# A change to a kernel

A Trainium2 kernel in Tile for eight cores. Each change is traced through the code before it is run; then its result is given, and at the end why.

## The inputs

From the reference program:

~~~python
D_MODEL = 1024
BATCH = 1
SEQ = 1024
DEPTH = 1
GRID_W = 64
CTX_LEN = 256
D_MIX = D_MODEL
ML_HEADS = 4
ML_HEAD_DIM = 128
ML_WIDTH = ML_HEADS * ML_HEAD_DIM
HG_HEADS = 4
HG_HEAD_DIM = 128
HG_WIDTH = HG_HEADS * HG_HEAD_DIM
ML_COLS = 4 * ML_WIDTH + 4 * ML_HEADS
HG_COLS = 5 * HG_WIDTH
IN_COLS = ML_COLS + HG_COLS
CONV_W = 3
D_FF = 2816
ML_CHUNK = 64
HG_CHUNK = 32
N_MOD = 6
EPS = 1e-6
kernel_name = "hybrid_mlstm_hgrn2_convffn_prefix_block"
F32 = jnp.float32
_drawn_inputs = setup_float32
def setup_float32(seed: int = 0) -> dict:
    key = jax.random.key(0)
    ks = jax.random.split(key, 24)
    nrm = lambda k, shape, s: jax.random.normal(k, shape, F32) * s
    L, D = DEPTH, D_MODEL
    gate_b = jnp.concatenate([
        nrm(ks[8], (L, ML_HEADS), 0.1),
        jnp.linspace(3.0, 6.0, ML_HEADS, dtype=F32)[None] + nrm(ks[9], (L, ML_HEADS), 0.1),
        nrm(ks[10], (L, ML_HEADS), 0.1),
        jnp.linspace(3.0, 6.0, ML_HEADS, dtype=F32)[None] + nrm(ks[11], (L, ML_HEADS), 0.1)], axis=-1)
    return {
        "x": nrm(ks[0], (BATCH, SEQ, D), 1.0),
        "c": nrm(ks[1], (BATCH, D), 1.0),
        "ctx": nrm(ks[2], (BATCH, CTX_LEN, D), 1.0),
        "c_ctx": nrm(ks[3], (D,), 1.0),
        "w_mod": nrm(ks[4], (L, D, N_MOD * D), D ** -0.5),
        "b_mod": nrm(ks[5], (L, N_MOD * D), 0.02),
        "norm1_w": 1.0 + nrm(ks[6], (L, D), 0.05),
        "w_in": nrm(ks[7], (L, D, IN_COLS), D ** -0.5),
        "mlstm_gate_b": gate_b,
        "mlstm_conv_w": nrm(ks[12], (L, CONV_W, CONV_W, 2 * ML_WIDTH), 1.0 / CONV_W),
        "mlstm_norm_w": 1.0 + nrm(ks[13], (L, ML_WIDTH), 0.05),
        "hgrn_lb_logits": nrm(ks[14], (2, L + 1, HG_WIDTH), 0.1),
        "hgrn_norm_w": 1.0 + nrm(ks[15], (L, HG_WIDTH), 0.05),
        "w_out": nrm(ks[16], (L, D_MIX, D), D_MIX ** -0.5),
        "norm2_w": 1.0 + nrm(ks[17], (L, D), 0.05),
        "w_up": nrm(ks[18], (L, D, 2 * D_FF), D ** -0.5),
        "ffn_conv_w": nrm(ks[19], (L, CONV_W, CONV_W, 2 * D_FF), 1.0 / CONV_W),
        "w_down": nrm(ks[20], (L, D_FF, D), D_FF ** -0.5),
        "final_norm_w": 1.0 + nrm(ks[21], (D,), 0.05),
    }
def setup_float32(seed=0):
    import zlib
    import numpy as np
    out = dict(_drawn_inputs(seed))
    spreads = {}
    factors = {'ctx': 3.131,
     'norm1_w': 2.676,
     'mlstm_norm_w': 13.486,
     'hgrn_lb_logits': 8.0,
     'hgrn_norm_w': 3.017,
     'norm2_w': 4.051}
    for name, (base, spread) in spreads.items():
        noise = np.random.default_rng([zlib.crc32(name.encode()), seed]).standard_normal(out[name].shape)
        drawn = base * np.exp(spread * noise) if base else spread * noise
        out[name] = __import__('jax').numpy.asarray(drawn.astype(out[name].dtype))
    for name, factor in factors.items():
        out[name] = (out[name] * factor).astype(out[name].dtype)
    return out
def setup_inputs():
    return {k: jnp.asarray(v).astype(jnp.bfloat16) for k, v in setup_float32(0).items()}
~~~

## The kernel

This version passes the check below. Parts that the changes do not touch are left out, as marked.

~~~python
import math
from concourse import mybir
import concourse.bass as bass
from concourse.kernels.custom_comms.operand import DstId, remote_transfer
from concourse.libnrt import PhysicalAddress, get_dma_mask_from_physical, logical_to_physical_core_id
BF = mybir.dt.bfloat16
F32 = mybir.dt.float32
U8 = mybir.dt.uint8
AF = mybir.ActivationFunctionType
ALU = mybir.AluOpType
AX = mybir.AxisListType
G = [list(range(8))]
EPS = 1e-6
LNS = math.log(128.0 ** -0.5)
SC = 128.0 ** -0.5
def input_shard_spec():
    return {}
def kernel(tc, ins, outs):
    nc = tc.nc
    pid = nc.partition_id()
    head = pid % 4
    typ = pid // 4
    def a2a(dst, src, pat):
        with tc.collective(replica_groups=G, shared_outs=[dst], sems=1) as cc:
            inc = cc.remote_dma_broadcast_einops(dst, src, remote_sem=cc.sems[0], rearrange=pat)
            cc.wait_inc(cc.sems[0], inc, acquire=[dst])
    def ag(dst, src, pat):
        with tc.collective(replica_groups=G, shared_outs=[dst], sems=1) as cc:
            inc = cc.remote_dma_broadcast_einops(dst, src, remote_sem=cc.sems[0], repeat=pat)
            cc.wait_inc(cc.sems[0], inc, acquire=[dst])
    def multi(pairs, kind, pat):
        with tc.collective(replica_groups=G, shared_outs=[d for d, _ in pairs], sems=len(pairs)) as cc:
            incs = [cc.remote_dma_broadcast_einops(d, s_, remote_sem=cc.sems[i], **{kind: pat}) for i, (d, s_) in enumerate(pairs)]
            for i, (d, _) in enumerate(pairs):
                cc.wait_inc(cc.sems[i], incs[i], acquire=[d])
# ... lines 36 to 48 left out
    def after(later, first):
        tc.add_manual_dep(later.ins, first.ins.name, mybir.DependencyInfo(mybir.DependencyClass.Sync, mybir.DependencyReason.DATA), reason="load order")
    mm = nc.tensor.matmul
    act = nc.scalar.activation
    V = nc.vector
    P = nc.gpsimd
    PE, ACT, DVE, POOL = mybir.EngineType.PE, mybir.EngineType.Activation, mybir.EngineType.DVE, mybir.EngineType.Pool
    LNEXP, SILU, EXP = "natural_log_exp_and_others", "silu_and_others", "exp_and_others"
    def table(name):
        nc.scalar.preload_act_table_set(name)
# ... lines 59 to 64 left out
    with es:
# ... lines 66 to 68 left out
        def ps(shape, dt=F32):
            return psp.tile(shape, dt, tag="ps", name="ps")
        def sb(shape, dt, name, tag=None):
            return pool.tile(shape, dt, name=name, tag=tag or name)
        def asel(out, in_, pattern, base, cm, op=ALU.is_ge, fill=0.0):
            P.affine_select(out=out, in_=in_, pattern=pattern, base=base, channel_multiplier=cm, compare_op=op, fill=fill)
# ... lines 75 to 107 left out
        HT = sb([128, 2, 8, 512], BF, "HT")
# ... lines 109 to 124 left out
        with tc.manual_schedule(engines={PE, ACT, DVE}):
# ... lines 126 to 158 left out
            for q in range(4):
                for i in range(2):
                    dt = 2 * q + i
                    o_ = snd[:, q // 2, 256 * (q % 2) + 128 * i:256 * (q % 2) + 128 * i + 128]
                    if q % 2 == 0:
                        act(out=o_, in_=pst[q][:, i, :], func=AF.Identity, scale=am[:, dt, 0:1], bias=mod1[:, dt, 0:1])
                    else:
                        V.tensor_scalar(out=o_, in0=pst[q][:, i, :], scalar1=am[:, dt, 0:1], scalar2=mod1[:, dt, 0:1], op0=ALU.mult, op1=ALU.add)
# ... lines 167 to 169 left out
        after(nc.sync.dma_start(out=wA[:, :, 0:128], in_=w_in[:, :, bass.ds(offA, 128)]), imod)
        after(nc.sync.dma_start(out=wA[:, :, 128:144], in_=w_in[:, :, 2048:2064]), imod)
# ... lines 172 to 201 left out
        mod2 = modg2[:].rearrange("p r j -> p (r j)")
        def mod2_mv():
            psm2 = ps([128, 4])
            for j in range(4):
                for k in range(8):
                    mm(psm2[:, j:j + 1], wmod2[:, k, j * 128:(j + 1) * 128], sc[:, 0, k:k + 1], start=(k == 0), stop=(k == 7))
            V.tensor_tensor(out=modl2[:], in0=psm2[:], in1=cols[:, 16:20], op=ALU.add)
        xT = sb([128, 8, 128], BF, "xT", tag="snd")
        def pre_tr(copy):
            pxt = ps([128, 8, 128], BF)
            for dt in range(8):
                nc.tensor.transpose(pxt[:, dt, :], xa[:, 128 * dt:128 * dt + 128], idb[:])
            copy(out=xT[:], in_=pxt[:])
            pf = ps([128, 2, 3, 10], BF)
            for ab in range(2):
                for j in range(3):
                    n_ = 128 if j < 2 else 96
                    nc.tensor.transpose(pf[0:n_, ab, j, 0:9], frow[:, ab, 128 * j:128 * j + n_], idb[0:9, 0:9])
            copy(out=fcw[:, :, 0:2], in_=pf[:, :, 0:2, 0:9])
            copy(out=fcw[0:96, :, 2], in_=pf[0:96, :, 2, 0:9])
# ... lines 222 to 227 left out
        def lat(p, h, i):
            return HT[:, p, 4 * h:4 * h + 4, 128 * i:128 * i + 128]
        def proj_ctx(w, evac):
            pc = ps([128, 8, 32])
            for k in range(8):
                mm(pc[:], w(k), HTc[:, k], start=(k == 0), stop=(k == 7))
            evac(pc[:].rearrange("p a b -> p (a b)"), -1)
        def proj_half(w, h, evac):
            pl = ps([128, 4, 128])
            for k in range(8):
                mm(pl[:], w(k), lat(k // 4, h, k % 4), start=(k == 0), stop=(k == 7))
            evac(pl[:].rearrange("p a b -> p (a b)"), h)
        def proj(w, with_ctx, evac):
            pl = [ps([128, 4, 128]) for _ in range(2)]
            for p in range(2):
                for h in range(2):
                    for i in range(4):
                        k = 4 * p + i
                        mm(pl[h][:], w(k), lat(p, h, i), start=(k == 0), stop=(k == 7))
            for h in range(2):
                evac(pl[h][:].rearrange("p a b -> p (a b)"), h)
            if with_ctx:
                proj_ctx(w, evac)
        def tokproj(w, c, n):
            pv = ps([128, n])
            for k in range(8):
                if c < 2:
                    lh = HTc[:, k, 4 * c:4 * c + 4, :].rearrange("p a b -> p (a b)")
                else:
                    lh = HT[:, k // 4, c - 2, 128 * (k % 4):128 * (k % 4) + 128]
                mm(pv[:], lh, w[:, k, 0:n], start=(k == 0), stop=(k == 7))
            return pv
        def seg(h):
            return slice(0, 256) if h < 0 else slice(256 + 512 * h, 768 + 512 * h)
        def finish(hs, gw, scale, lnsc):
            n = len(hs)
            l0 = hs[0][0]
            hss = pool.tile([128, n], F32, name="hss", bufs=3)
            jk = pool.tile([128, 128], BF, name="jk", bufs=2)
            mx = pool.tile([128, n, 128], BF, name="mx", bufs=3)
            for i, (_, h_) in enumerate(hs):
                act(out=jk[:], in_=h_, func=AF.Square, scale=scale, accum_out=hss[:, i:i + 1])
            act(out=hss[:], in_=hss[:], func=AF.Ln, scale=1.0 / 128, bias=epst[:])
            if lnsc is None:
                act(out=hss[:], in_=hss[:], func=AF.Exp, scale=-0.5)
            else:
                act(out=hss[:], in_=hss[:], func=AF.Exp, scale=-0.5, bias=lnsc)
            for i, (l, h_) in enumerate(hs):
                V.scalar_tensor_tensor(out=mx[:, i, :], in0=h_, scalar=hss[:, i:i + 1], in1=gw[:, l, :], op0=ALU.mult, op1=ALU.mult)
            def transpose():
                pt = ps([128, n, 128], BF)
                for i in range(n):
                    nc.tensor.transpose(pt[:, i, :], mx[:, i, :], idb[:])
                V.tensor_copy(out=sout[:, l0:l0 + n, :], in_=pt[:])
            return transpose
        def border(t, rows_, cols_):
            P.memset(t[:, 0:1, :], 0.0)
            P.memset(t[:, rows_ - 1:rows_, :], 0.0)
            P.memset(t[:, :, 0:1], 0.0)
            P.memset(t[:, :, cols_ - 1:cols_], 0.0)
        def mlstm():
# ... lines 289 to 309 left out
            PT = (3, 4, 5, 7, 2)
            dg = sb([128, 2, 5, 128], BF, "dg")
            table(LNEXP)
            gt = sb([128, 10, 16], F32, "gt")
            def evv(pv, c):
                V.tensor_tensor(out=gt[:, c, :], in0=pv[:, 128:144], in1=gb[:], op=ALU.add)
                act(out=vall[:, c, 0:128], in_=pv[:, 0:128], func=AF.Copy)
            pvs = [ps([128, 144]) for _ in range(6)]
            for p in range(2):
# ... lines 319 to 333 left out
            for t_, o_ in ((fg, 4), (ig, 0)):
                V.tensor_copy(out=t_[:, 0, :].unsqueeze(2), in_=gt[:, :, bass.ds(o_ + head, 1)])
                V.tensor_copy(out=t_[:, 1, 1::-1].unsqueeze(2), in_=gt[:, 0:2, bass.ds(8 + o_ + head, 1)])
                V.tensor_copy(out=t_[:, 1, 9:1:-1].unsqueeze(2), in_=gt[:, 2:10, bass.ds(8 + o_ + head, 1)])
            def evpad(pad):
                def f(p, h):
                    if h < 0:
                        act(out=cpad[:, 1:257], in_=p, func=AF.Copy)
                    else:
                        act(out=pad[:, 1 + 8 * h:9 + 8 * h, 1:65], in_=p.rearrange("p (a b) -> p a b", b=64), func=AF.Copy)
                return f
            qT = sb([128, 1024], BF, "qT")
            kT = sb([128, 1280], BF, "kT")
            ac = [sb([128, 16, 64], F32, f"ac{i}") for i in range(2)]
            pad2 = (kpad, qpad)
            w9 = lambda i, t: cwc[:, i, t:t + 1]
            vw = lambda i, t: pad2[i][:, t // 3:t // 3 + 16, t % 3:t % 3 + 64]
            def cbegin(i, ts):
                P.tensor_scalar(out=ac[i][:], in0=vw(i, 0), scalar1=w9(i, 0), scalar2=0.0, op0=ALU.mult, op1=ALU.add)
                for t in ts:
                    b_ = base.tile([128, 16, 64], F32, name="acb", tag="wmod1") if t == 2 else sb([128, 16, 64], F32, "acb2")
                    act(out=b_[:], in_=vw(i, t), func=AF.Copy, scale=w9(i, t))
                    P.tensor_tensor(out=ac[i][:], in0=ac[i][:], in1=b_[:], op=ALU.add)
            def ctaps(i, ts):
                for t in ts:
                    if i == 0 and t == 0:
                        V.tensor_scalar(out=ac[i][:], in0=vw(i, t), scalar1=w9(i, t), scalar2=None, op0=ALU.mult)
                        continue
                    V.scalar_tensor_tensor(out=ac[i][:], in0=vw(i, t), scalar=w9(i, t), in1=ac[i][:], op0=ALU.mult, op1=ALU.add)
            pcx = {}
            def conv(i, h):
                if h < 0:
                    pck = ps([128, 256])
                    for t in range(3):
                        mm(pck[:], dg[:, 0, t, :], cpad[:, t:t + 256], start=(t == 0), stop=(t == 2))
                    pcx[0, -1] = pck
                    return
                pcv = ps([128, 8, 64])
                for ti, t in enumerate(PT[0:5 - i]):
                    dy, dx = t // 3, t % 3
                    mm(pcv[:], dg[:, i, ti, :], pad2[i][:, 8 * h + dy:8 * h + dy + 8, dx:dx + 64], start=(ti == 0), stop=(ti == 4 - i))
                pcx[i, h] = pcv
            def ctotal(i, h):
                a_ = ac[i][:, 8 * h:8 * h + 8]
                V.tensor_tensor(out=a_, in0=pcx[i, h][:], in1=a_, op=ALU.add)
                o = kT[:, 256 + 512 * h:768 + 512 * h] if i == 0 else qT[:, 512 * h:512 * h + 512]
                act(out=o, in_=a_.rearrange("p a b -> p (a b)"), func=AF.Silu)
            def col(d, l):
                return l + 2 if d == 0 else 9 - l
            nf = sb([128, 2, 10], F32, "nf")
            V.tensor_scalar(out=nf[:], in0=fg[:], scalar1=-1.0, scalar2=0.0, op0=ALU.mult, op1=ALU.max)
            af = sb([128, 2, 10], F32, "af")
            V.scalar_tensor_tensor(out=af[:], in0=fg[:], scalar=-1.0, in1=fg[:], op0=ALU.mult, op1=ALU.min)
            act(out=af[:], in_=af[:], func=AF.Exp)
            act(out=af[:], in_=af[:], func=AF.Ln, bias=1.0)
            wk, wq = (lambda k: wB[:, k, 0:128]), (lambda k: wB[:, k, 128:256])
            proj_half(wk, 0, evpad(kpad))
            lf = sb([128, 2, 10], F32, "lf")
# ... lines 392 to 431 left out
            M = sb([10, 2, 128], F32, "M")
            V.tensor_tensor(out=M[:], in0=ml[:], in1=ex[:].unsqueeze(2).to_broadcast([10, 2, 128]), op=ALU.max)
            ME = sb([128, 2, 11], F32, "ME")
            V.tensor_copy(out=ME[:].rearrange("p a b -> p (a b)"), in_=pe[:, 0:22])
            ws = sb([128, 2, 10], F32, "ws")
            V.tensor_sub(out=ws[:], in0=gc[:], in1=ME[:, :, 1:11])
            act(out=ws[:], in_=ws[:], func=AF.Exp)
            dec = sb([128, 2, 10], F32, "dec")
            V.tensor_sub(out=dec[:], in0=ME[:, :, 0:10], in1=ME[:, :, 1:11])
            act(out=dec[:], in_=dec[:], func=AF.Exp)
            MEs = sb([128, 2, 10], F32, "MEs")
            V.tensor_scalar(out=MEs[:], in0=ME[:, :, 0:10], scalar1=LNS, scalar2=None, op0=ALU.add)
            gs = sb([128, 2, 10], F32, "gs")
            V.tensor_scalar(out=gs[:], in0=gc[:], scalar1=LNS, scalar2=None, op0=ALU.add)
            GM = sb([128, 2, 8, 128], F32, "GM")
            for h in range(2):
                for d in range(2):
                    c0 = col(d, 4 * h)
                    cs_ = slice(c0, c0 + 4) if d == 0 else slice(c0, c0 - 4, -1)
                    P.tensor_tensor(out=GM[:, d, 4 * h:4 * h + 4], in0=mneg[:, d:d + 1, :].to_broadcast([128, 4, 128]), in1=gs[:, d, cs_].unsqueeze(2).to_broadcast([128, 4, 128]), op=ALU.subtract)
            pm = ps([128, 2, 10])
            for d in range(2):
# ... lines 454 to 458 left out
            V.tensor_tensor(out=emm[:], in0=pm[:], in1=bc[:], op=ALU.add)
            act(out=emm[:], in_=emm[:], func=AF.Exp, scale=-1.0)
            table(SILU)
            act(out=kT[:, 0:256], in_=pcx[0, -1][:], func=AF.Silu)
# ... lines 463 to 470 left out
            W = sb([128, 2, 8, 128], BF, "W")
            tho = sb([128, 8, 128], F32, "tho")
            def oproj(h):
                pv = ps([128, 4, 128])
                for i in range(4):
                    for k in range(8):
                        mm(pv[:, i, :], HT[:, k // 4, 4 * h + i, 128 * (k % 4):128 * (k % 4) + 128], wA[:, k, 144:272], start=(k == 0), stop=(k == 7))
                return lambda: act(out=tho[:, 4 * h:4 * h + 4, :], in_=pv[:], func=AF.Tanh, scale=0.5)
            def mask(d, h):
                h4 = slice(4 * h, 4 * h + 4)
                pM = ps([128, 4, 128])
                for i in range(4):
                    c_ = col(d, 4 * h + i)
                    mm(pM[:, i, :], Mt[:, d, c_:c_ + 1].to_broadcast([128, 128]), idf[:], start=True, stop=True)
                V.tensor_tensor(out=GM[:, d, h4], in0=pM[:], in1=GM[:, d, h4], op=ALU.add)
                act(out=W[:, d, h4, :], in_=GM[:, d, h4], func=AF.Exp, scale=-1.0)
                for i in range(4):
                    c_ = col(d, 4 * h + i)
                    act(out=wi[:, d, 4 * h + i, :], in_=pM[:, i, :], func=AF.Exp, scale=-1.0, bias=MEs[:, d, c_:c_ + 1])
            kw = sb([128, 2, 10, 128], BF, "kw")
            pk = [ps([128, 8, 128], BF), ps([128, 2, 128], BF)]
            for c in range(2):
                nc.tensor.transpose(pk[1][:, c, :], kT[:, 128 * c:128 * c + 128], idb[:])
            for l in range(8):
                nc.tensor.transpose(pk[0][:, l, :], kT[:, 256 + 128 * l:384 + 128 * l], idb[:])
            V.tensor_tensor(out=kw[:, 0, 0:2, :], in0=pk[1][:], in1=ws[:, 0, 0:2].unsqueeze(2).to_broadcast([128, 2, 128]), op=ALU.mult)
            V.tensor_tensor(out=kw[:, 1, 1::-1, :], in0=pk[1][:], in1=ws[:, 1, 1::-1].unsqueeze(2).to_broadcast([128, 2, 128]), op=ALU.mult)
            V.tensor_tensor(out=kw[:, 0, 2:9, :], in0=pk[0][:, 0:7], in1=ws[:, 0, 2:9].unsqueeze(2).to_broadcast([128, 7, 128]), op=ALU.mult)
            V.tensor_tensor(out=kw[:, 1, 8:1:-1, :], in0=pk[0][:, 1:8], in1=ws[:, 1, 8:1:-1].unsqueeze(2).to_broadcast([128, 7, 128]), op=ALU.mult)
            Cf = sb([128, 2, 2, 129], F32, "Cf")
            Cb = sb([128, 2, 9, 129], BF, "Cb")
            qi = sb([128, 2, 1024], BF, "qi")
            Pm = sb([128, 2, 8, 128], BF, "Pm")
            def state(c):
                pu = ps([128, 2, 129])
                for d in range(2):
                    n_ = c if d == 0 else (1 - c if c < 2 else 11 - c)
                    mm(pu[:, d, :], kw[:, d, c, :], vall[:, n_, :], start=True, stop=True)
                for d in range(2):
                    if c == 0:
                        V.tensor_copy(out=Cf[:, d, 0, :], in_=pu[:, d, :])
                    else:
                        V.scalar_tensor_tensor(out=Cf[:, d, c % 2, :], in0=Cf[:, d, (c + 1) % 2, :], scalar=dec[:, d, c:c + 1], in1=pu[:, d, :], op0=ALU.mult, op1=ALU.add)
                if c >= 1:
                    P.tensor_copy(out=Cb[:, :, c, :], in_=Cf[:, :, c % 2, :])
# ... lines 516 to 534 left out
            for h in range(2):
                pS = ps([128, 4, 128])
                pS2.append(pS)
                for i in range(4):
                    l = 4 * h + i
# ... lines 540 to 549 left out
            P.tensor_scalar(out=tho[:], in0=tho[:], scalar1=1.0, scalar2=1.0, op0=ALU.add, op1=ALU.mult)
            P.tensor_tensor(out=gw[:], in0=tho[:], in1=nwh[:].unsqueeze(1).to_broadcast([128, 8, 128]), op=ALU.mult)
            for d in range(2):
                V.tensor_tensor(out=qi[:, d, :], in0=qT[:], in1=wi[:, d].rearrange("p a b -> p (a b)"), op=ALU.mult)
# ... lines 554 to 557 left out
            den = sb([128, 2, 8], F32, "den")
            mod2_mv()
            pre_tr(lambda out, in_: act(out=out, in_=in_, func=AF.Copy))
            groups = ((0, 1, 2), (3, 4, 5), (6, 7))
            pOs, hss, mxs = [], [], []
            def s_out(g):
                ls = groups[g]
                n_ = len(ls)
                p_ = []
                for d in range(2):
                    pO = ps([128, 3, 129])
                    p_.append(pO)
                    for i, l in enumerate(ls):
                        mm(pO[:, i, :], Pm[:, d, l, :], vall[:, l + 2, :], start=True, stop=False)
                        mm(pO[:, i, :], qi[:, d, 128 * l:128 * l + 128], Cb[:, d, col(d, l) - 1, :], start=False, stop=True)
                pOs.append(p_)
                for d in range(2):
                    c0 = col(d, ls[0])
                    em = emm[:, d, c0:c0 + n_] if d == 0 else emm[:, d, c0:c0 - n_:-1]
                    V.scalar_tensor_tensor(out=den[:, d, ls[0]:ls[0] + n_], in0=p_[d][:, 0:n_, 128], scalar=-1.0, in1=em, op0=ALU.mult, op1=ALU.max)
                for d in range(2):
                    dn = den[:, d, ls[0]:ls[0] + n_]
                    V.tensor_tensor(out=dn, in0=dn, in1=p_[d][:, 0:n_, 128], op=ALU.max)
                V.reciprocal(out=den[:, :, ls[0]:ls[0] + n_], in_=den[:, :, ls[0]:ls[0] + n_])
            def s_first(g):
                for i, l in enumerate(groups[g]):
                    act(out=hsum[:, l, :], in_=pOs[g][0][:, i, 0:128], func=AF.Copy, scale=den[:, 0, l:l + 1])
            def s_second(g):
                for i, l in enumerate(groups[g]):
                    V.scalar_tensor_tensor(out=hsum[:, l, :], in0=pOs[g][1][:, i, 0:128], scalar=den[:, 1, l:l + 1], in1=hsum[:, l, :], op0=ALU.mult, op1=ALU.add)
            def s_sq(g):
                hs_ = sb([128, 3], F32, f"hss{g}")
                hss.append(hs_)
                for i, l in enumerate(groups[g]):
                    jk = pool.tile([128, 128], BF, name="jk", bufs=2)
                    act(out=jk[:], in_=hsum[:, l, :], func=AF.Square, accum_out=hs_[:, i:i + 1])
            def s_rs(g):
                hs_ = hss[g][:, 0:len(groups[g])]
                act(out=hs_, in_=hs_, func=AF.Ln, scale=1.0 / 128, bias=epst[:])
                act(out=hs_, in_=hs_, func=AF.Exp, scale=-0.5)
            def s_mix(g):
                mx = sb([128, 3, 128], BF, f"mx{g}")
                mxs.append(mx)
                for i, l in enumerate(groups[g]):
                    V.scalar_tensor_tensor(out=mx[:, i, :], in0=hsum[:, l, :], scalar=hss[g][:, i:i + 1], in1=gw[:, l, :], op0=ALU.mult, op1=ALU.mult)
            def s_tr(g):
                ls = groups[g]
                pt = ps([128, 3, 128], BF)
                for i in range(len(ls)):
                    nc.tensor.transpose(pt[:, i, :], mxs[g][:, i, :], idb[:])
                V.tensor_copy(out=sout[:, ls[0]:ls[0] + len(ls), :], in_=pt[:, 0:len(ls)])
# ... lines 609 to 629 left out
        def hgrn():
            olb = sb([128, 2], F32, "olb")
            nolb = sb([128, 2, 2], F32, "nolb")
            cl = cols[:, 20:24].rearrange("p (d e) -> p d e", e=2)
            V.tensor_tensor(out=olb[:].unsqueeze(2), in0=cl[:, :, 1:2], in1=cl[:, :, 0:1], op=ALU.subtract)
            act(out=olb[:], in_=olb[:], func=AF.Tanh, scale=0.5)
            V.tensor_scalar(out=olb[:], in0=olb[:], scalar1=0.25, scalar2=0.25, op0=ALU.mult, op1=ALU.add)
            V.tensor_scalar(out=olb[:], in0=olb[:], scalar1=0.5 - 2.0 ** -25, scalar2=None, op0=ALU.min)
# ... lines 638 to 664 left out
            def masks_b():
                V.tensor_copy(out=m8[:, 0], in_=mb[:])
                pmt = ps([128, 3, 128])
                for i in range(3):
                    nc.tensor.transpose(pmt[:, i, :], mb[:, i, :], idf[:])
                V.tensor_copy(out=m8[:, 1], in_=pmt[:])
            SH = []
            for d in range(2):
                t_ = sb([128, 8, 128], BF, f"SH{d}")
                V.memset(t_[:], 0.0)
                SH.append(t_)
            hq = sb([128, 1024], BF, "hq")
            th, kh, e1, e1i, eP, eQ, t8 = [], [], [], [], [], [], []
            def zproj(d):
                t_ = sb([128, 1280], F32, f"th{d}")
                th.append(t_)
                def evz(p, h):
                    act(out=t_[:, seg(h)], in_=p, func=AF.Tanh, scale=0.5)
                proj(lambda k: wA[:, k, 144 * d:144 * d + 128], True, evz)
            cs8, d1s = [], []
            def keep(d):
                kh.append(sb([128, 1280], BF, f"kh{d}"))
                k1, k0 = (nolb[:, 0, 0:1], olb[:, 0:1]) if d == 0 else (ob2[:, 1:2], ob2[:, 0:1])
                P.tensor_scalar(out=kh[d][:], in0=th[d][:], scalar1=k1, scalar2=k0, op0=ALU.mult, op1=ALU.add)
            def prep_ln(d):
                lfh = sb([128, 1280], F32, f"lfh{d}")
                cs = sb([128, 160, 8], F32, f"cs{d}")
                csf = cs[:].rearrange("p a b -> p (a b)")
                rm = (rmask if d == 0 else rmb)[:].rearrange("p a b -> p (a b)")
                f1, f0 = (olb[:, 0:1], nolb[:, 1, 0:1]) if d == 0 else (ob2[:, 0:1], ob2[:, 2:3])
                act(out=lfh[:], in_=th[d][:], func=AF.Ln, scale=f1, bias=f0)
                if d == 0:
                    V.tensor_tensor_scan(out=csf, data0=rm, data1=lfh[:], initial=0.0, op0=ALU.mult, op1=ALU.add)
                else:
                    V.tensor_tensor_scan(out=csf[:, ::-1], data0=rm[:, ::-1], data1=lfh[:, ::-1], initial=0.0, op0=ALU.mult, op1=ALU.add)
                cs8.append(cs)
            def center(d):
                cs = cs8[d]
                mid = 3 if d == 0 else 4
                d1 = sb([128, 160, 8], F32, f"d1{d}", tag=f"lfh{d}")
                d1s.append(d1)
                P.tensor_tensor(out=d1[:], in0=cs[:], in1=cs[:, :, mid:mid + 1].to_broadcast([128, 160, 8]), op=ALU.subtract)
            eC, tE = [], []
            sqe = sb([128, 1024], F32, "sq")
            def prep_exp(d):
                cs = cs8[d]
                end = 7 if d == 0 else 0
                d1 = d1s[d]
                d1f = d1[:].rearrange("p a b -> p (a b)")
                e1.append(sb([128, 1024], BF, f"e1{d}"))
                e1i.append(sb([128, 1280], BF, f"e1i{d}"))
                t8.append(sb([128, 160], F32, f"t8{d}"))
                eC.append(sb([128, 1024], BF, f"eP{d}"))
                tE.append(sb([128, 160], F32, f"tE{d}"))
                act(out=e1i[d][:], in_=d1f, func=AF.Exp, scale=-1.0)
                act(out=tE[d][:].unsqueeze(2), in_=d1[:, :, end:end + 1], func=AF.Exp)
                if d == 0:
                    act(out=sqe[:], in_=sqe[:], func=AF.Ln, bias=1.0)
                    act(out=sqe[:], in_=sqe[:], func=AF.Exp, scale=-1.0)
                act(out=e1[d][:], in_=d1f[:, 256:1280], func=AF.Exp)
                act(out=eC[d][:], in_=cs[:, 32:160].rearrange("p a b -> p (a b)"), func=AF.Exp)
                act(out=t8[d][:].unsqueeze(2), in_=cs[:, :, end:end + 1], func=AF.Exp)
            b8 = lambda t: t.rearrange("p (a b) -> p a b", b=8)
            def prod_k(d):
                eQ.append(sb([128, 1280], BF, f"eQ{d}"))
                V.tensor_tensor(out=e1i[d][:], in0=kh[d][:], in1=e1i[d][:], op=ALU.mult)
                P.tensor_tensor(out=b8(eQ[d][:]), in0=b8(e1i[d][:]), in1=tE[d][:].unsqueeze(2).to_broadcast([128, 160, 8]), op=ALU.mult)
            def prod_q(d):
                V.tensor_tensor(out=e1[d][:], in0=hq[:], in1=e1[d][:], op=ALU.mult)
                V.tensor_tensor(out=eC[d][:], in0=hq[:], in1=eC[d][:], op=ALU.mult)
                eP.append(eC[d])
            def scores(k_ap, q_ap, sel_fn):
                out = []
                for h in range(2):
                    pS = ps([128, 4, 128])
                    for i in range(4):
                        l = 4 * h + i
                        mm(pS[:, i, :], k_ap[:, 128 * l:128 * l + 128], q_ap[:, 128 * l:128 * l + 128], start=True, stop=True)
                    out.append(lambda pS=pS, h=h: sel_fn(pS, h))
                return out
            def run(fs):
                for f in fs:
                    f()
            def cpred(d, mi):
                def f(pS, h):
                    V.copy_predicated(out=SH[d][:, 4 * h:4 * h + 4, :], mask=m8[:, d, mi, :].unsqueeze(1).to_broadcast([128, 4, 128]), data=pS[:])
                return f
            def crect(d, L):
                def f(pS, h):
                    for b in range(128 // (2 * L)):
                        s0 = 2 * L * b + (L if d else 0)
                        t0 = 2 * L * b + (0 if d else L)
                        act(out=SH[d][s0:s0 + L, 4 * h:4 * h + 4, t0:t0 + L], in_=pS[s0:s0 + L, :, t0:t0 + L], func=AF.Copy)
                return f
            late = []
            def level(d, L):
                qP, kQ = eP[d], eQ[d]
                if L == 8:
                    f = cpred(d, 1)
                elif L == 16 and d == 1:
                    f = cpred(d, 2)
                else:
                    f = crect(d, L)
                sel = scores(kQ[:, 256:1280], qP[:], f)
                qv = qP[:].rearrange("p (b h l) -> p b h l", h=2, l=L)
                kv = kQ[:].rearrange("p (b h l) -> p b h l", h=2, l=L)
                tv = t8[d][:].rearrange("p (b h) -> p b h", h=2)
                nb = 1280 // (2 * L)
                nl = 1024 // (2 * L)
                hi, lo = (1, 0) if d == 0 else (0, 1)
                def wide_q():
                    (P if L == 64 else V).tensor_tensor(out=qv[:, :, hi, :], in0=qv[:, :, hi, :], in1=tv[:, nb - nl:nb, lo:lo + 1].to_broadcast([128, nl, L]), op=ALU.mult)
                if L < 64:
                    wide_q()
                else:
                    late.append(wide_q)
                (V if L == 64 and d == 1 else P).tensor_tensor(out=kv[:, :, lo, :], in0=kv[:, :, lo, :], in1=tv[:, :, hi:hi + 1].to_broadcast([128, nb, L]), op=ALU.mult)
                tn = sb([128, nb], F32, f"t{2 * L}_{d}")
                V.tensor_tensor(out=tn[:].unsqueeze(2), in0=tv[:, :, 0:1], in1=tv[:, :, 1:2], op=ALU.mult)
                t8[d] = tn
                return sel
            def sigmoid_rows(e, x_ap):
                act(out=e, in_=x_ap, func=AF.Exp, scale=-1.0)
                act(out=e, in_=e, func=AF.Ln, bias=1.0)
                act(out=e, in_=e, func=AF.Exp, scale=-1.0)
            hqp = []
            def evq(p, h):
                hqp.append((p, h))
            vgr = sb([128, 10, 256], BF, "vgr")
            vall = vgr[:, :, 0:128]
            def vg(cs_):
                for c in cs_:
                    pv = tokproj(wB, c, 256 if c >= 2 else 128)
                    act(out=vgr[:, c, 0:256 if c >= 2 else 128], in_=pv[:], func=AF.Copy)
            zproj(0)
            table(LNEXP)
            keep(0)
            prep_ln(0)
            t_ = sb([128, 1280], F32, "th1")
            th.append(t_)
            def evz(p, h):
                sigmoid_rows(t_[:, seg(h)], p)
            proj(lambda k: wA[:, k, 144:272], True, evz)
            center(0)
            masks_b()
            proj(lambda k: wH[:, k, :], False, evq)
            prep_ln(1)
            keep(1)
            for p, h in hqp:
                act(out=sqe[:, 512 * h:512 * h + 512], in_=p, func=AF.Exp, scale=-1.0)
            center(1)
            prep_exp(0)
            prod_k(0)
            for p, h in hqp:
                V.tensor_tensor(out=hq[:, 512 * h:512 * h + 512], in0=p, in1=sqe[:, 512 * h:512 * h + 512], op=ALU.mult)
            prod_q(0)
            vg((0, 1, 2, 3, 4, 5))
            prep_exp(1)
            vg((6,))
            b0 = scores(e1i[0][:, 256:1280], e1[0][:], cpred(0, 0))
            b0[0]()
            prod_k(1)
            b0[1]()
            prod_q(1)
            vg((7,))
            l08 = level(0, 8)
            vg((8,))
            b1 = scores(e1i[1][:, 256:1280], e1[1][:], cpred(1, 0))
            run(l08)
            l18 = level(1, 8)
            l016 = level(0, 16)
            run(b1)
            vg((9,))
            run(l18)
            l116 = level(1, 16)
            run(l016)
            gw = sb([128, 8, 128], F32, "gw")
            gn = sb([128, 8, 128], F32, "cs0")
            sigmoid_rows(gw[:], vgr[:, 2:10, 128:256])
            l032 = level(0, 32)
            run(l116)
            run(l032)
            l132 = level(1, 32)
            run(l132)
            kqs = []
            Sf = sb([128, 2, 2, 128], F32, "Sf")
            Sb = sb([128, 2, 9, 128], BF, "Sb")
            def keys(d):
                t_ = sb([128, 10, 128], BF, f"kqs{d}")
                kqs.append(t_)
                pk = [ps([128, 8, 128], BF), ps([128, 2, 128], BF)]
                for c in range(2):
                    nc.tensor.transpose(pk[1][:, c, :], eQ[d][:, 128 * c:128 * c + 128], idb[:])
                for l in range(d, 7 + d):
                    nc.tensor.transpose(pk[0][:, l, :], eQ[d][:, 256 + 128 * l:384 + 128 * l], idb[:])
                a, b = ((0, 4), (4, 7)) if d == 0 else ((4, 8), (1, 4))
                if d == 0:
                    act(out=t_[:, 0:2, :], in_=pk[1][:], func=AF.Copy)
                    act(out=t_[:, 2 + a[0]:2 + a[1], :], in_=pk[0][:, a[0]:a[1], :], func=AF.Copy)
                else:
                    V.tensor_copy(out=t_[:, 0:2, :], in_=pk[1][:])
                    V.tensor_copy(out=t_[:, 2 + a[0]:2 + a[1], :], in_=pk[0][:, a[0]:a[1], :])
                act(out=t_[:, 2 + b[0]:2 + b[1], :], in_=pk[0][:, b[0]:b[1], :], func=AF.Copy)
            l064 = level(0, 64)
            l164 = level(1, 64)
            run(l064)
            run(l164)
            keys(0)
            keys(1)
            for f in late:
                f()
            P.tensor_tensor(out=gn[:], in0=vgr[:, 2:10, 128:256], in1=nw[:, 1:2, :].to_broadcast([128, 8, 128]), op=ALU.mult)
            P.tensor_tensor(out=gw[:], in0=gw[:], in1=gn[:], op=ALU.mult)
            mod2_mv()
            pre_tr(lambda out, in_: act(out=out, in_=in_, func=AF.Copy))
            def state_mm(cs_):
                pu = ps([128, 2, 2, 128])
                for i, c in enumerate(cs_):
                    for d in range(2):
                        n_ = c if d == 0 else (1 - c if c < 2 else 11 - c)
                        mm(pu[:, i, d, :], kqs[d][:, n_, :], vall[:, n_, :], start=True, stop=True)
                return [pu[:, i] for i in range(len(cs_))]
            def state(c, pu):
                for d in range(2):
                    n_ = c if d == 0 else (1 - c if c < 2 else 11 - c)
                    if c == 0:
                        V.tensor_copy(out=Sf[:, d, 0, :], in_=pu[:, d, :])
                    else:
                        V.scalar_tensor_tensor(out=Sf[:, d, c % 2, :], in0=Sf[:, d, (c + 1) % 2, :], scalar=t8[d][:, n_:n_ + 1], in1=pu[:, d, :], op0=ALU.mult, op1=ALU.add)
                if c >= 1:
                    act(out=Sb[:, :, c, :], in_=Sf[:, :, c % 2, :], func=AF.Copy)
            pOs, hss, mxs = {}, {}, {}
            def s_out(g):
                pO = ps([128, 2, 128])
                pOs[g] = pO
                for i, l in enumerate((g, 7 - g)):
                    mm(pO[:, i, :], SH[0][:, l, :], vall[:, l + 2, :], start=True, stop=False)
                    mm(pO[:, i, :], SH[1][:, l, :], vall[:, l + 2, :], start=False, stop=False)
                    mm(pO[:, i, :], eP[0][:, 128 * l:128 * l + 128], Sb[:, 0, l + 1, :], start=False, stop=False)
                    mm(pO[:, i, :], eP[1][:, 128 * l:128 * l + 128], Sb[:, 1, 8 - l, :], start=False, stop=True)
            def s_sq(g):
                hs_ = sb([128, 2], F32, f"hss{g}")
                hss[g] = hs_
                for i in range(2):
                    jk = pool.tile([128, 128], BF, name="jk", bufs=2)
                    act(out=jk[:], in_=pOs[g][:, i, :], func=AF.Square, scale=SC, accum_out=hs_[:, i:i + 1])
                act(out=hs_[:], in_=hs_[:], func=AF.Ln, scale=1.0 / 128, bias=epst[:])
                act(out=hs_[:], in_=hs_[:], func=AF.Exp, scale=-0.5, bias=lnsc[:])
            mx = sb([128, 8, 128], BF, "mx")
            ptr = ps([128, 8, 128], BF)
            def s_mix(g):
                for i, l in enumerate((g, 7 - g)):
                    V.scalar_tensor_tensor(out=mx[:, l, :], in0=pOs[g][:, i, :], scalar=hss[g][:, i:i + 1], in1=gw[:, l, :], op0=ALU.mult, op1=ALU.mult)
            def s_tr(g):
                for l in (g, 7 - g):
                    nc.tensor.transpose(ptr[:, l, :], mx[:, l, :], idb[:])
            pus = []
            for c in range(0, 9, 2):
                pus += state_mm(range(c, min(c + 2, 9)))
            for c in range(6):
                state(c, pus[c])
            s_out(3)
            state(6, pus[6])
            s_sq(3)
            s_out(2)
            state(7, pus[7])
            s_sq(2)
            s_out(1)
            state(8, pus[8])
            s_mix(3)
            s_out(0)
            s_sq(1)
            s_mix(2)
            s_tr(3)
            s_tr(2)
            s_sq(0)
            s_mix(1)
            V.tensor_copy(out=sout[:, 2:6, :], in_=ptr[:, 2:6, :])
            s_tr(1)
            s_mix(0)
            act(out=sout[:, 1, :], in_=ptr[:, 1, :], func=AF.Copy)
            act(out=sout[:, 6, :], in_=ptr[:, 6, :], func=AF.Copy)
            s_tr(0)
            act(out=sout[:, 0, :], in_=ptr[:, 0, :], func=AF.Copy)
            V.tensor_copy(out=sout[:, 7, :], in_=ptr[:, 7, :])
        with tc.If(pid < 4) as cmp:
            with tc.sbuf_pool(name="ml", bufs=1) as pool, tc.manual_schedule(engines={PE, ACT, DVE, POOL}):
                mlstm()
        with cmp.Else():
            with tc.sbuf_pool(name="hg", bufs=1) as pool, tc.manual_schedule(engines={PE, ACT, DVE, POOL}):
                hgrn()
        with tc.manual_schedule(engines={PE, ACT, DVE, POOL}):
            rin = base.tile([128, 8, 128], BF, name="rin", tag="junk")
# ... lines 958 to 962 left out
            a2m = base.tile([128, 8], F32, name="a2m")
            V.scalar_tensor_tensor(out=a2m[:], in0=mod2[:, 16:24], scalar=1.0, in1=cols[:, 8:16], op0=ALU.add, op1=ALU.mult)
            grow = base.tile([128, 1024], F32, name="grow", tag="gm")
# ... lines 966 to 968 left out
            GROW = ((1, 24),)
            def rows_g2():
              for gi, b0 in GROW:
                for q in range(2):
                    pgm = ps([128, 4, 128])
                    for i in range(4):
                        dt = b0 + q * 4 + i
                        mm(pgm[:, i, :], mod2[:, dt:dt + 1].to_broadcast([128, 128]), idf[:], start=True, stop=True)
                    V.tensor_copy(out=grow[:, 512 * q:512 * q + 512], in_=pgm[:].rearrange("p a b -> p (a b)"))
            POT = {(j, ab): (0, 2) if j + ab else () for j in range(3) for ab in range(2)}
            DVT = {k: (6, 8, 1) if v else (0, 2, 6, 8, 1) for k, v in POT.items()}
            PET = [[3, 4, 5, 7]] * 3
            def diag(j):
                n_ = 128 if j < 2 else 96
                out = []
                for ab in range(2):
                    for t in PET[j]:
                        out.append(P.tensor_scalar(out=fd[0:n_, ab, j, t, 0:n_], in0=idb[0:n_, 0:n_], scalar1=fcw[0:n_, ab, j, t:t + 1], scalar2=0.0, op0=ALU.mult, op1=ALU.add))
                return out
            pads = []
            for i in range(2):
                p_ = sb([128, 2, 18, 66], BF, f"fpad{i}")
                for ab in range(2):
                    border(p_[:, ab], 18, 66)
                pads.append(p_)
            diag(0)
            junk = base.tile([128, 1024], BF, name="junkf", tag="junk")
            x1 = base.tile([128, 1024], F32, name="x1", tag="wB")
            x1T = base.tile([128, 8, 128], F32, name="x1T", tag="HTr")
            sq = base.tile([128, 8, 128], BF, name="sq", tag="HTc")
            hn = base.tile([128, 8, 128], F32, name="hn", tag="wmod1")
            h2 = sb([128, 4, 256], BF, "h2")
            H2 = base.tile([128, 4, 8, 256], BF, name="H2", tag="HT")
            prs = ps([128, 128])
            def rsum(q):
                for dt in (2 * q, 2 * q + 1):
                    mm(prs[:], onesb[:], sq[:, dt, :], start=(dt == 0), stop=(dt == 7))
# ... lines 1006 to 1018 left out
            r2 = sb([128, 128], F32, "r2")
            act(out=r2[:], in_=prs[:], func=AF.Ln, scale=1.0 / 1024, bias=epst[:])
            act(out=r2[:], in_=r2[:], func=AF.Exp, scale=-0.5)
            for q in range(4):
                d2 = slice(2 * q, 2 * q + 2)
                V.tensor_tensor(out=hn[:, d2, :], in0=x1T[:, d2, :], in1=r2[:].unsqueeze(1).to_broadcast([128, 2, 128]), op=ALU.mult)
                for i in range(2):
                    dt = 2 * q + i
                    o_ = h2[:, q, 128 * i:128 * i + 128]
                    if i < 1:
                        act(out=o_, in_=hn[:, dt, :], func=AF.Identity, scale=a2m[:, dt:dt + 1], bias=mod2[:, 8 + dt:9 + dt])
                    else:
                        V.tensor_scalar(out=o_, in0=hn[:, dt, :], scalar1=a2m[:, dt:dt + 1], scalar2=mod2[:, 8 + dt:9 + dt], op0=ALU.mult, op1=ALU.add)
# ... lines 1032 to 1041 left out
        U = sb([128, 3, 8, 128], BF, "U")
# ... lines 1043 to 1045 left out
        def upmm(j, ab, ps2, q):
            n_ = 128 if j < 2 else 96
            for h in range(2):
                for i in range(2):
                    k = 2 * q + i
                    ffirst.append(mm(ps2[h][0:n_], wup[:, k, ab, 128 * j:128 * j + n_], H2[:, q, 4 * h:4 * h + 4, 128 * i:128 * i + 128], start=(k == 0), stop=(k == 7)))
        def upev(j, ab, ps2):
            n_ = 128 if j < 2 else 96
            for h in range(2):
                act(out=pads[j % 2][0:n_, ab, 1 + 8 * h:9 + 8 * h, 1:65], in_=ps2[h][0:n_].rearrange("p a (r c) -> p (a r) c", c=64), func=AF.Copy)
        def up(j, ab):
            ps2 = [ps([128, 4, 128]) for _ in range(2)]
            for q in range(4):
                upmm(j, ab, ps2, q)
            upev(j, ab, ps2)
        def view(j, ab, t):
            n_ = 128 if j < 2 else 96
            return pads[j % 2][0:n_, ab, t // 3:t // 3 + 16, t % 3:t % 3 + 64]
        def begin(j, ab):
            n_ = 128 if j < 2 else 96
            a_ = pool.tile([128, 16, 64], F32, name=f"acc{ab}", bufs=2)
            accs[j, ab] = a_
            w = lambda t: fcw[0:n_, ab, j, t:t + 1]
            for i, t in enumerate(POT[j, ab]):
                if i == 0:
                    P.tensor_scalar(out=a_[0:n_], in0=view(j, ab, t), scalar1=w(t), scalar2=0.0, op0=ALU.mult, op1=ALU.add)
                else:
                    b_ = base.tile([128, 16, 64], F32, name="accb", tag=("wA", "HTc")[ab])
                    act(out=b_[0:n_], in_=view(j, ab, t), func=AF.Copy, scale=w(t))
                    P.tensor_tensor(out=a_[0:n_], in0=a_[0:n_], in1=b_[0:n_], op=ALU.add)
        def taps(j, ab):
            n_ = 128 if j < 2 else 96
            a_ = accs[j, ab]
            w = lambda t: fcw[0:n_, ab, j, t:t + 1]
            for t in DVT[j, ab]:
                if not POT[j, ab] and t == 0:
                    V.tensor_scalar(out=a_[0:n_], in0=view(j, ab, t), scalar1=w(t), scalar2=None, op0=ALU.mult)
                    continue
                V.scalar_tensor_tensor(out=a_[0:n_], in0=view(j, ab, t), scalar=w(t), in1=a_[0:n_], op0=ALU.mult, op1=ALU.add)
        def conv(j, ab):
            n_ = 128 if j < 2 else 96
            pad = pads[j % 2]
            pcs[j, ab] = []
            for h in range(2):
                pcv = ps([128, 8, 64])
                pcs[j, ab].append(pcv)
                for i, t in enumerate(PET[j]):
                    dy, dx = t // 3, t % 3
                    mm(pcv[0:n_], fd[0:n_, ab, j, t, 0:n_], pad[0:n_, ab, 8 * h + dy:8 * h + dy + 8, dx:dx + 64], start=(i == 0), stop=(i == len(PET[j]) - 1))
        def total(j, ab, now=True):
            n_ = 128 if j < 2 else 96
            a_ = accs[j, ab]
            s_ = pool.tile([128, 16, 64], BF, name=f"sum{ab}", bufs=2)
            sums[j, ab] = s_
            for h in range(2):
                h8 = slice(8 * h, 8 * h + 8)
                V.tensor_tensor(out=(a_ if ab == 0 else s_)[0:n_, h8], in0=pcs[j, ab][h][0:n_], in1=a_[0:n_, h8], op=ALU.add)
            if ab == 0 and now:
                silu(j)
        def silu(j):
            n_ = 128 if j < 2 else 96
            for h8 in (slice(0, 8), slice(8, 16)):
                act(out=sums[j, 0][0:n_, h8], in_=accs[j, 0][0:n_, h8], func=AF.Silu)
        def gate(j):
            n_ = 128 if j < 2 else 96
            V.tensor_tensor(out=u[0:n_, j].rearrange("p a b -> p (a b)"), in0=sums[j, 0][0:n_].rearrange("p a b -> p (a b)"), in1=sums[j, 1][0:n_].rearrange("p a b -> p (a b)"), op=ALU.mult)
        def send(j):
            a2a(U[:, j], u[:, j], "R p S t -> S p R t")
        wdn = sb([128, 3, 8, 1024], BF, "wdn")
        wd = ins["w_down"][0].rearrange("(r k) c -> k r c", k=352)
        fnw = base.tile([128, 1024], BF, name="fnw", tag="snd")
        y = base.tile([128, 1024], F32, name="y", tag="wA")
        yf = base.tile([128, 1024], F32, name="yf", tag="wmod1")
        yo = base.tile([128, 1024], BF, name="yo", tag="wH")
        s3 = sb([128, 8], F32, "s3")
        SEG = ((0, 512), (512, 768), (768, 1024))
        with tc.manual_schedule(engines={PE, ACT, DVE}):
# ... lines 1123 to 1178 left out
            P.tensor_tensor(out=s3[:, 5:6], in0=s3[:, 4:5], in1=mhalf[:, 0:1], op=ALU.pow)
            act(out=yo[:, 0:384], in_=yf[:, 0:384], func=AF.Copy, scale=s3[:, 5:6])
            V.tensor_scalar(out=yo[:, 384:1024], in0=yf[:, 384:1024], scalar1=s3[:, 5:6], scalar2=None, op0=ALU.mult)
        yg = base.tile([128, 4, 8, 256], BF, name="yg", tag="HT")
# ... lines 1183 to 1187 left out
~~~

## The check

Each version is built for the chip and then run in the instruction-level simulator with its race detector on. The run must end, and the outputs must be finite and agree with the reference within bounds. A version can fail by a data race, a semaphore race, a deadlock, NaN or inf, wrong values, a read of memory that it has not written, or a refusal by the build. The simulator fills memory that was never written with NaN and refuses most reads of bytes that still belong to an earlier tile. Tile gives a tile its slot at its first write; tiles of one tag take their slots in the order in which the code first writes them, while other ready work may be reordered; a deadlock over slots is found when the kernel is built.

## Change 1, to the kernel above

~~~diff
--- before.py
+++ after.py
@@ -706,22 +706,20 @@
                 P.tensor_tensor(out=d1[:], in0=cs[:], in1=cs[:, :, mid:mid + 1].to_broadcast([128, 160, 8]), op=ALU.subtract)
             eC, tE = [], []
             sqe = sb([128, 1024], F32, "sq")
-            def prep_exp(d):
+            def prep_k(d):
+                end = 7 if d == 0 else 0
+                e1i.append(sb([128, 1280], BF, f"e1i{d}"))
+                tE.append(sb([128, 160], F32, f"tE{d}"))
+                act(out=e1i[d][:], in_=d1s[d][:].rearrange("p a b -> p (a b)"), func=AF.Exp, scale=-1.0)
+                act(out=tE[d][:].unsqueeze(2), in_=d1s[d][:, :, end:end + 1], func=AF.Exp)
+            def prep_q(d):
+                e1.append(sb([128, 1024], BF, f"e1{d}"))
+                act(out=e1[d][:], in_=d1s[d][:, 32:160].rearrange("p a b -> p (a b)"), func=AF.Exp)
+            def prep_c(d):
+                end = 7 if d == 0 else 0
                 cs = cs8[d]
-                end = 7 if d == 0 else 0
-                d1 = d1s[d]
-                d1f = d1[:].rearrange("p a b -> p (a b)")
-                e1.append(sb([128, 1024], BF, f"e1{d}"))
-                e1i.append(sb([128, 1280], BF, f"e1i{d}"))
                 t8.append(sb([128, 160], F32, f"t8{d}"))
                 eC.append(sb([128, 1024], BF, f"eP{d}"))
-                tE.append(sb([128, 160], F32, f"tE{d}"))
-                act(out=e1i[d][:], in_=d1f, func=AF.Exp, scale=-1.0)
-                act(out=tE[d][:].unsqueeze(2), in_=d1[:, :, end:end + 1], func=AF.Exp)
-                if d == 0:
-                    act(out=sqe[:], in_=sqe[:], func=AF.Ln, bias=1.0)
-                    act(out=sqe[:], in_=sqe[:], func=AF.Exp, scale=-1.0)
-                act(out=e1[d][:], in_=d1f[:, 256:1280], func=AF.Exp)
                 act(out=eC[d][:], in_=cs[:, 32:160].rearrange("p a b -> p (a b)"), func=AF.Exp)
                 act(out=t8[d][:].unsqueeze(2), in_=cs[:, :, end:end + 1], func=AF.Exp)
             b8 = lambda t: t.rearrange("p (a b) -> p a b", b=8)
@@ -731,6 +729,7 @@
                 P.tensor_tensor(out=b8(eQ[d][:]), in0=b8(e1i[d][:]), in1=tE[d][:].unsqueeze(2).to_broadcast([128, 160, 8]), op=ALU.mult)
             def prod_q(d):
                 V.tensor_tensor(out=e1[d][:], in0=hq[:], in1=e1[d][:], op=ALU.mult)
+            def prod_c(d):
                 V.tensor_tensor(out=eC[d][:], in0=hq[:], in1=eC[d][:], op=ALU.mult)
                 eP.append(eC[d])
             def scores(k_ap, q_ap, sel_fn):
@@ -793,9 +792,13 @@
             vgr = sb([128, 10, 256], BF, "vgr")
             vall = vgr[:, :, 0:128]
             def vg(cs_):
+                run(vg_mm(cs_))
+            def vg_mm(cs_):
+                out = []
                 for c in cs_:
                     pv = tokproj(wB, c, 256 if c >= 2 else 128)
-                    act(out=vgr[:, c, 0:256 if c >= 2 else 128], in_=pv[:], func=AF.Copy)
+                    out.append(lambda pv=pv, c=c: act(out=vgr[:, c, 0:256 if c >= 2 else 128], in_=pv[:], func=AF.Copy))
+                return out
             zproj(0)
             table(LNEXP)
             keep(0)
@@ -813,25 +816,33 @@
             for p, h in hqp:
                 act(out=sqe[:, 512 * h:512 * h + 512], in_=p, func=AF.Exp, scale=-1.0)
             center(1)
-            prep_exp(0)
+            prep_k(0)
             prod_k(0)
+            act(out=sqe[:], in_=sqe[:], func=AF.Ln, bias=1.0)
+            act(out=sqe[:], in_=sqe[:], func=AF.Exp, scale=-1.0)
             for p, h in hqp:
                 V.tensor_tensor(out=hq[:, 512 * h:512 * h + 512], in0=p, in1=sqe[:, 512 * h:512 * h + 512], op=ALU.mult)
+            vgs = vg_mm(range(6))
+            prep_q(0)
             prod_q(0)
-            vg((0, 1, 2, 3, 4, 5))
-            prep_exp(1)
-            vg((6,))
+            prep_k(1)
+            prod_k(1)
+            run(vgs[0:2])
             b0 = scores(e1i[0][:, 256:1280], e1[0][:], cpred(0, 0))
-            b0[0]()
-            prod_k(1)
-            b0[1]()
+            prep_c(0)
+            run(b0)
+            prod_c(0)
+            prep_q(1)
+            prep_c(1)
+            run(vgs[2:6])
+            l08 = level(0, 8)
             prod_q(1)
-            vg((7,))
-            l08 = level(0, 8)
-            vg((8,))
+            prod_c(1)
+            vg((6, 7))
             b1 = scores(e1i[1][:, 256:1280], e1[1][:], cpred(1, 0))
             run(l08)
             l18 = level(1, 8)
+            vg((8,))
             l016 = level(0, 16)
             run(b1)
             vg((9,))
@@ -875,8 +886,6 @@
                 f()
             P.tensor_tensor(out=gn[:], in0=vgr[:, 2:10, 128:256], in1=nw[:, 1:2, :].to_broadcast([128, 8, 128]), op=ALU.mult)
             P.tensor_tensor(out=gw[:], in0=gw[:], in1=gn[:], op=ALU.mult)
-            mod2_mv()
-            pre_tr(lambda out, in_: act(out=out, in_=in_, func=AF.Copy))
             def state_mm(cs_):
                 pu = ps([128, 2, 2, 128])
                 for i, c in enumerate(cs_):
@@ -892,7 +901,10 @@
                     else:
                         V.scalar_tensor_tensor(out=Sf[:, d, c % 2, :], in0=Sf[:, d, (c + 1) % 2, :], scalar=t8[d][:, n_:n_ + 1], in1=pu[:, d, :], op0=ALU.mult, op1=ALU.add)
                 if c >= 1:
-                    act(out=Sb[:, :, c, :], in_=Sf[:, :, c % 2, :], func=AF.Copy)
+                    if c < 6:
+                        act(out=Sb[:, :, c, :], in_=Sf[:, :, c % 2, :], func=AF.Copy)
+                    else:
+                        P.tensor_copy(out=Sb[:, :, c, :], in_=Sf[:, :, c % 2, :])
             pOs, hss, mxs = {}, {}, {}
             def s_out(g):
                 pO = ps([128, 2, 128])
@@ -923,6 +935,8 @@
                 pus += state_mm(range(c, min(c + 2, 9)))
             for c in range(6):
                 state(c, pus[c])
+            mod2_mv()
+            pre_tr(P.tensor_copy)
             s_out(3)
             state(6, pus[6])
             s_sq(3)
~~~

### Trace

1. The hunks in order.
 - Hunk 1 splits `prep_exp(d)` into `prep_k`, `prep_q` and `prep_c`. It touches SBUF tiles `e1i{d}`, `tE{d}`, `e1{d}`, `t8{d}`, `eP{d}`, and takes the two `sqe` activations out.
 - Hunk 2 splits `prod_q` into `prod_q` and `prod_c`, which now carries `eP.append`.
 - Hunk 3 adds `vg_mm`, which returns deferred evacuations of PSUM tiles (tag "ps").
 - Hunk 4 reorders the calls from `prep_k(0)` to `vg((8,))`.
 - Hunk 5 removes `mod2_mv()` and `pre_tr(...)` before `state_mm`.
 - Hunk 6 moves the `Sb` copy to `P.tensor_copy` for c = 6, 7, 8.
 - Hunk 7 puts `mod2_mv()` and `pre_tr(P.tensor_copy)` after the six first `state` calls.

2. List indices after the split. Is any list read before its append? `prep_k(0)` appends `e1i[0]`, `tE[0]`; `prod_k(0)` then appends `eQ[0]` and reads both. `prep_q(0)` appends `e1[0]` before `prod_q(0)`. `prep_k(1)`, `prod_k(1)` give index 1. `prep_c(0)` appends `t8[0]` and `eC[0]`; `prod_c(0)` appends `eP[0]`. `level(0, 8)` reads `eP[0]`, `eQ[0]`, `t8[0]`, all present. `prep_q(1)`, `prep_c(1)`, `prod_q(1)`, `prod_c(1)` stand before `level(1, 8)`. All indices hold.

3. Shapes. `d1s[d][:, 32:160]` rearranged is 128 × 8 = 1024 columns, equal to `d1f[:, 256:1280]`. The same elements reach `e1[d]`.

4. `sqe`. The first Exp into `sqe` comes from the `hqp` loop; the Ln and the Exp now stand after `prod_k(0)` and before the `hq` products. The chain exp(-x), ln(1+e), exp(-ln) is complete before `in1=sqe[...]` is read, with Tile ordering the ACT write and the DVE read. Values match.

5. `hq` and the products. `prod_q(0)` reads `hq` after both halves are written. `prod_c(0)` comes later and multiplies `eC[0]` once. `level(0, 8)` issues its scores from `eP[0]` after that, then rescales it. `prod_q(1)` and `prod_c(1)` follow on other tiles. `b0` reads `e1i[0]` after `prod_k(0)` and `e1[0]` after `prod_q(0)`; the writers come first in the code.

6. Do the pending PSUM tiles of `vg_mm(range(6))` exhaust eight banks and make a cycle? Each [128, 256] F32 tile is 1 KiB and takes one bank. Two `hqp` tiles are live until the `hq` products, which stand before `vgs` in code. Then six tiles are pending. `run(vgs[0:2])` evacuates two, leaving four; `b0` takes two, making six. `run(b0)` needs only `e1`, `e1i` and the masks. `run(vgs[2:6])` empties the rest before `l08` takes two. `vg((6, 7))` evacuates as it goes; `b1` makes four with `l08`. After `run(l08)`, `l18` makes four, `vg((8,))` passes through, and `l016` makes six. No consumer waits in its engine's order behind a producer that needs its bank.

7. A late read of a shared tag: `d1` for direction d lies in tag `lfh{d}`, and `gn` takes tag `cs0`. The last reads of `cs0` are in `prep_c(0)`; `gn` is first written much later by Pool. The slot passes on after its readers.

8. Hunk 6. Pool reads `Sf[:, :, c % 2, :]` and writes `Sb[:, :, c, :]`. Both are `sb` tiles in SBUF, and the same form stands in the mLSTM branch (`P.tensor_copy(out=Cb[:, :, c, :], in_=Cf[...])`). For c = 6 it reads `Sf` slot 0, which `state(8)` rewrites; that is a tracked dependency between two engines. For c = 8, `Sb[:, :, 8, :]` is read by `s_out(0)`: for g = 0, `l = 7` uses `Sb[:, 0, 8, :]` and `l = 0` uses `Sb[:, 1, 8, :]`. `s_out(0)` stands after `state(8)`. This is legal and ordered.

9. Hunk 7: which memory does the passed copy read? `pre_tr(copy)` has
 `pxt = ps([128, 8, 128], BF)`,
 `nc.tensor.transpose(pxt[:, dt, :], ...)` for dt = 0..7, then
 `copy(out=xT[:], in_=pxt[:])`.
 With `copy = P.tensor_copy` and `P = nc.gpsimd`, this is a GpSimd copy whose input is `pxt`. The pool `psp` is created in a left-out line. Yet `pxt` is a TensorE output, and by the Trainium skill's PSUM page TensorE writes only to PSUM; so `pxt` lies in PSUM whatever that line says.

10. Can GpSimd read it? The PSUM page states that GpSimd can neither read nor write PSUM, and that a GpSimd operation with a PSUM operand fails the compiler back end's verifier with "GPSIMD Instructions cannot access PSUM". Does something reroute the call? The name `P` fixes the engine; it is not the engine-agnostic form. The earlier caller passed `lambda out, in_: act(...)`, on ScalarE, which has a PSUM port, and the mLSTM branch still does. The two further calls, `copy(out=fcw[:, :, 0:2], in_=pf[:, :, 0:2, 0:9])` and `copy(out=fcw[0:96, :, 2], in_=pf[0:96, :, 2, 0:9])`, read the transposes' output `pf` and break the same rule. So three instructions in the `cmp.Else()` block are illegal, and no condition at build time removes them.

11. The remainder of hunk 7, briefly. `psm2`, `pxt` and `pf` need one bank each beside `pus`, five tiles of which the first three (c = 0..5) are consumed before. `ptr` takes its bank only at its first transpose. That fits in eight. `mod2_mv` evacuates with `V.tensor_tensor` from PSUM, one PSUM tensor input, legal.

12. Weighing. The reordered exponentials, the deferred evacuations and the `Sb` copies close in steps 2 to 8. The one fault is the GpSimd copy out of PSUM, which is certain on every schedule, since operand memory and engine are fixed in the code. It would be met when the kernel is built, before any simulated value exists. The forecast is that the build refuses the kernel over a GpSimd instruction with a PSUM operand.

Verdict before the run: the build refuses it (chance of passing: 2 in 100).

### Result

The version was refused by the build.

~~~text
ValueError: I-1574 (InstTensorCopy): ins[0], tensor 'ps_1565', is in PSUM, which the Pool engine (nc.gpsimd) cannot read or write, and the compiler refuses it. Issue this instruction on nc.vector or nc.scalar, or give it a tensor in SBUF
~~~

## Trying a fix

Steps 9 and 10 found it: `pre_tr(P.tensor_copy)` issues I-1574, an InstTensorCopy on Pool whose ins[0], 'ps_1565', is in PSUM, likely `pxt`. The `pf` copies share the slip. One argument mends all three; `V.tensor_copy` reads PSUM and keeps them off ScalarE.

~~~diff
--- before.py
+++ after.py
@@ -937,5 +937,5 @@
                 state(c, pus[c])
             mod2_mv()
-            pre_tr(P.tensor_copy)
+            pre_tr(V.tensor_copy)
             s_out(3)
             state(6, pus[6])
~~~

All three copies now run on VectorE, which reads PSUM, and the `Sb` copies left on Pool touch only SBUF. VectorE waits for the transposes before `state(6)`. They need no later VectorE work: five `pus` tiles plus `psm2`, `pxt` and `pf` fill eight banks, and `s_out(3)` reuses one freed by the first states. The remaining risk is a fault in the reordered first half, which the build refusal could have hidden; it seems small. Chance of passing: 90 in 100.

The patched version passed the check.

The run confirms that the patched version builds and agrees with the reference; it was not run on a chip. The patch cures the fault: the three copies now read PSUM from VectorE. It gives up the move of these copies to Pool, and in `hgrn()` they stand in VectorE's order before `state(6)`. A copy through `act` would also be legal. The forecast's fit in eight banks is a guess, since the pool `psp` is created in a left-out line.

## Why change 1 failed

The deciding rule, that GpSimd can neither read nor write PSUM, stands in the message and equally in the Trainium skill's PSUM page. Before the change the `hgrn()` call passed `lambda out, in_: act(out=out, in_=in_, func=AF.Copy)`, so the same copies ran on ScalarE, which can read PSUM; the mLSTM branch still does so.

On a chip. The build refuses this version, so no program exists and nothing reaches a chip.

The trace in hindsight. Steps 9 and 10 decided it, and both hold.

Two details of step 6 are false. The first is "Each [128, 256] F32 tile is 1 KiB", said of all six pending tiles. For c = 0 and 1 `tokproj` gets n = 128, so those two are [128, 128], 512 bytes; each still takes one bank, and the counts of six, four and six stand on recount. The second is that `vg((6, 7))` "evacuates as it goes": `vg` now calls `run(vg_mm(cs_))`, which issues the matmuls of both chunks before either copy, so two tiles are pending beside the two of `l08`, four in all, and the fit is not harmed. Steps 6 and 11 measure against eight banks, while the buffer count of `psp` is left out.

The patched version keeps the reordered exponentials, the deferred evacuations, the Pool copies into `Sb` and the place of `pre_tr` after the first six states. Its pass settles the doubts of steps 2 to 8 and the order in step 11 for the simulator, for all of them together and with the `pre_tr` copies on VectorE.

To carry over. When a copy routine passed as an argument is switched to GpSimd, check inside the callee where every tile it reads or writes lives: an output of a TensorE transpose is in PSUM, which GpSimd can neither read nor write.
